# A change to a kernel

A Trainium2 kernel in raw Bass. Each change is traced through the code before it is run; then its result is given, and at the end why.

## The inputs

From the reference program:

~~~python
D_MODEL = 1024
BATCH = 1
SEQ = 1024
DEPTH = 1
GRID_W = 64
CTX_LEN = 256
D_RWKV = 512
D_CONV = 512
RWKV_HEAD = 64
RWKV_HEADS = D_RWKV // RWKV_HEAD
CONV_WIDTH = 3
LORA_W = 64
LORA_A = 64
LORA_G = 128
N_EXPERTS = 16
EC_CAPACITY = 2
D_EXPERT = 1024
NORM_EPS = 1e-6
GN_EPS = 64e-5
RWKV_COLS = 3 * D_RWKV + LORA_W + LORA_A + LORA_G
CONV_COLS = 3 * D_CONV
D_IN = RWKV_COLS + CONV_COLS
HEAD_DIM = 64
A_HEADS = D_MODEL // (2 * HEAD_DIM)
A_KV_HEADS = max(1, A_HEADS // 4)
A_WINDOW = 128
B_HEADS = D_MODEL // (2 * HEAD_DIM)
B_PATTERNS = ((128, 1), (512, 4), (2048, 16))
BLOCK = 128
ROPE_THETA = 10000.0
EPS = 1e-6
NEG = -1e30
A_WIDTH = A_HEADS * HEAD_DIM
A_KV_WIDTH = A_KV_HEADS * HEAD_DIM
B_WIDTH = B_HEADS * HEAD_DIM
MIX_WIDTH = A_WIDTH + B_WIDTH
IN_SPLITS = (A_WIDTH, A_KV_WIDTH, A_KV_WIDTH, A_WIDTH, B_WIDTH, B_WIDTH, B_WIDTH, B_WIDTH)
IN_WIDTH = sum(IN_SPLITS)
_drawn_inputs = setup_inputs
def setup_inputs(seed=0):
    out = dict(first_inputs(seed))
    for name, value in second_inputs(seed + 1).items():
        if name != "x":
            out[name + "_2"] = value
    return out
def setup_inputs(seed=0):
    import zlib
    import numpy as np
    out = dict(_drawn_inputs(seed))
    spreads = {}
    factors = {'c_ctx': 3.86,
     'norm1_g': 5.147,
     'norm2_g': 8.0,
     'w_lora_up': 22.987,
     'a0': 2.817,
     'k_k': 24.163,
     'k_a': 5.674,
     'gn_g': 64.0,
     'gn_b': 64.0,
     'final_g': 2.77,
     'norm_gain_2': 3.054,
     'q_norm_a_2': 8.0,
     'k_norm_a_2': 8.0,
     'sinks_a_2': 200.0,
     'q_norm_b_2': 8.0,
     'k_norm_b_2': 8.0}
    for name, (base, spread) in spreads.items():
        noise = np.random.default_rng([zlib.crc32(name.encode()), seed]).standard_normal(out[name].shape)
        drawn = base * np.exp(spread * noise) if base else spread * noise
        out[name] = __import__('jax').numpy.asarray(drawn.astype(out[name].dtype))
    for name, factor in factors.items():
        out[name] = (out[name] * factor).astype(out[name].dtype)
    return out
~~~

## The kernel

This version passes the check below. Parts that the changes do not touch are left out, as marked.

~~~python
from contextlib import ExitStack
import numpy as np
import concourse.bass as bass
from concourse import mybir
F32 = mybir.dt.float32
F32R = mybir.dt.float32r
U32 = mybir.dt.uint32
ALU = mybir.AluOpType
ACT = mybir.ActivationFunctionType
AX = mybir.AxisListType.X
P = 128
D = 1024
KT = D // P
T = 1024
TT = T // P
# ... lines 16 to 20 left out
NCH = TA // C
NCC = TC // C
HD = 64
HP = 4
NRW = 14
NE = 16
CAP = 128
SECOND = 32
# ... lines 29 to 39 left out
    parts = {
        "ident": (p == j),
        "flip": (p + j == P - 1),
        "head": (p // C == j // C),
        "chunk": np.broadcast_to((np.arange(8 * C) % C != 0)[None, :], (P, 8 * C)),
        "eye": (q == t),
# ... lines 46 to 57 left out
    at, cols = 0, []
# ... lines 59 to 100 left out
def sb(nc, ctx, name, shape, dt=F32):
    return ctx.enter_context(nc.sbuf_tensor(name, shape, dt))
# ... lines 103 to 112 left out
def sems(nc, signals, *names):
    return [signals.new(n) for n in names]
def ring_sems(nc, signals, name, n):
    return [signals.new(f"{name}{i}") for i in range(n)]
def phase_project(nc, g, ctx0):
    NB = 4
    NX = TA // P
    WR, SR, RR, MR = 2, 3, 4, 2
# ... lines 121 to 132 left out
    FIRST = order.index(("rw", 8))
    turns = {FIRST + 2 + j: j for j in range(HP)}
    BLOCKS_OF = (range(0, 4), range(4, 8), range(8, 10))
    with ExitStack() as ctx:
# ... lines 137 to 141 left out
        sq = rest[:, 0, :]
        part = rest[:, 1, :].rearrange("p (r n) -> p r n", r=2)
# ... lines 144 to 164 left out
        loaded, rows_t, cols, sig_ok, cond_ok = sems(nc, ctx0, "par_loaded", "par_turned", "par_cols", "par_sig", "par_cond")
# ... lines 166 to 312 left out
        def _(dve):
# ... lines 314 to 335 left out
            def put(i):
                dve.wait_ge(turned, i + 1)
                dve.tensor_copy(xT[:, 0:4, i * P:(i + 1) * P], g.ps[2 * (i % 2)][:, :].rearrange("p (k t) -> p k t", t=P)).then_inc(put_v, 1)
# ... lines 339 to 368 left out
            def shift(n, j, dst):
                src = raw[:, n % RR, :]
# ... lines 371 to 373 left out
                pairs = [(d[:, :, 1:], s[:, :, :-1]), (d[:, :, :-1], s[:, :, 1:]),
                         (d[:, 1:, :], s[:, :-1, :]), (d[:, :-1, :], s[:, 1:, :]),
                         (dst[:, 1:TC], src[:, 0:TC - 1]), (dst[:, 0:TC - 1], src[:, 1:TC])]
                for i, (o, f) in enumerate(pairs):
                    ins = dve.scalar_tensor_tensor(o, f, g.mus[:, j, i:i + 1], o, ALU.mult, ALU.add)
# ... lines 379 to 426 left out
        def _(pe):
# ... lines 428 to 475 left out
            for n in range(NT):
# ... lines 477 to 481 left out
                parts = ((wl, hTh), (wh, hTl), (wh, hTh))
# ... lines 483 to 506 left out
def phase_wkv(nc, g, ctx0):
# ... lines 508 to 511 left out
    W = HP * C
# ... lines 513 to 526 left out
    def heads(ap):
# ... lines 528 to 530 left out
    HALVES = (slice(0, C), slice(C, P))
    with ExitStack() as ctx:
# ... lines 533 to 573 left out
        up_in, zeroed, tanh_ok, halved, fade_done, chain_v, chain_a, chain_p = sems(
# ... lines 575 to 605 left out
        def _(pool):
            step = Chain(pool, chain_p)
            for d in range(2):
                ins = pool.memset(group[0].sv[d][HALVES[d], :, :], 0.0)
# ... lines 610 to 613 left out
            def fade(s):
# ... lines 615 to 617 left out
                for d in range(2):
                    ins = pool.tensor_tensor(faded[HALVES[d], :, :], v.sv[d][HALVES[d], :, :],
# ... lines 620 to 646 left out
            def first_inverse(s, name):
                v, lo = group[s % 2], 0 if name == "y0a" else HP
                pool.wait_ge(dve_done[s % 2], at("dve", s, "g1" if name == "y0a" else "g3"))
                for d in range(2):
                    ins = pool.tensor_tensor(v.y[HALVES[d], lo:lo + HP], v.gram[d][HALVES[d], lo:lo + HP, 0],
# ... lines 652 to 667 left out
        def _(act):
# ... lines 669 to 674 left out
            def inverse(s, l):
                v = group[s % 2]
                act.wait_ge(pe_done[s % 2], at("pe", s, f"d{l}"))
                for i in range(2):
                    ins = act.activation(v.y[:, i::2, :], heads(v.Q[i][:, 0:W]), ACT.Copy)
                ins.then_inc(act_done[s % 2], 1)
            def end_columns(s, p):
                v = group[s % 2]
                act.wait_ge(dve_done[s % 2], at("dve", s, f"g{p}"))
                banks = v.P if p % 2 else v.Q
                for d in range(2):
                    ins = act.activation(v.gram[d][:, 2 * p:2 * p + 2, 2],
# ... lines 687 to 692 left out
            def take_u(s):
                v = group[s % 2]
                act.wait_ge(pe_done[s % 2], at("pe", s, "u"))
                for d in range(2):
                    ins = act.activation(v.uv[d][HALVES[d], :, :], heads(v.B[1][HALVES[d], :]), ACT.Copy)
                ins.then_inc(act_done[s % 2], 1)
            def copy_a(s):
                v = group[s % 2]
                act.wait_ge(pool_done[s % 2], at("pool", s, "y0"))
                for d in range(2):
                    ins = act.activation(v.gram[d][HALVES[d], :, 0], v.are[s // 2 % 2][HALVES[d], :, 0], ACT.Copy)
# ... lines 704 to 761 left out
        def _(dve):
# ... lines 763 to 770 left out
            def level(s, l):
# ... lines 772 to 774 left out
                for i in range(2):
                    ins = dve.tensor_tensor(v.w[:, i], heads(v.P[i][:, 0:W]), lev, ALU.mult)
                ins.then_inc(dve_done[s % 2], 1)
            def gram(s, p):
                v = group[s % 2]
                dve.wait_ge(pe_done[s % 2], at("pe", s, f"g{p}"))
                banks = v.P if p % 2 else v.Q
                for d in range(2):
                    ins = dve.tensor_tensor(v.gram[d][:, 2 * p:2 * p + 2, 0:2].rearrange("p h a t -> p h (a t)"),
# ... lines 784 to 791 left out
            def new_state(s):
# ... lines 793 to 795 left out
                for d in range(2):
                    ins = dve.tensor_tensor(n.sv[d][HALVES[d], :, :], heads(v.B[2][HALVES[d], :]), faded[HALVES[d], :, :], ALU.add)
                ins.then_inc(dve_done[s % 2], 1)
            def outputs(s):
                v, first = group[s % 2], s < NCC + (NCH - NCC) // 2
# ... lines 801 to 803 left out
                for d in range(2):
                    c = chunk_of(s, d) - NCC
                    dst, src = g.yT[:, :, c * C:(c + 1) * C], heads(v.B[d][:, 0:W])
                    ins = dve.tensor_copy(dst, src) if first else dve.tensor_tensor(dst, dst, src, ALU.add)
                ins.then_inc(y_taken[s % 2], 1)
            def logits(s):
                v = group[s % 2]
                dve.wait_ge(lora_done[s % 2], th(s))
                for kind, dst in enumerate((v.sw, v.a)):
                    ins = dve.tensor_tensor(dst, heads(v.Q[kind][:, :]), over_tokens(g.unit(kind)), ALU.add)
# ... lines 814 to 823 left out
            def chunk_end(s):
                v = group[s % 2]
                dve.wait_ge(exp_done[s % 2], th(s))
                for d in range(2):
                    ins = dve.tensor_copy(v.end[s // 2 % 2][HALVES[d], :], v.gx[HALVES[d], :, 0 if d else C - 1])
# ... lines 829 to 891 left out
        def _(pe):
# ... lines 893 to 934 left out
            def gram(s, p):
# ... lines 936 to 947 left out
                banks = v.P if p % 2 else v.Q
# ... lines 949 to 954 left out
            def logits(s):
# ... lines 956 to 959 left out
                for half in range(2):
                    for j in range(HP):
                        n, c0 = HP * half + j, (2 * j + half) * C
# ... lines 963 to 1047 left out
def phase_heads_out(nc, g, ctx0, blocks):
# ... lines 1049 to 1059 left out
    with ExitStack() as ctx:
# ... lines 1061 to 1064 left out
        sq = gt
# ... lines 1066 to 1069 left out
        widen = sb(nc, ctx, "gn_widen", [C, HP * P])
        ka2 = sb(nc, ctx, "two_less_k_a", [P, HP])
        w = sb(nc, ctx, "ada_w_second", [P, RING, 4, 512])
        part = sb(nc, ctx, "ada_part", [P, 2, 512])
# ... lines 1074 to 1077 left out
        loaded, chain_v = sems(nc, ctx0, "ho_loaded", "ho_chain")
# ... lines 1079 to 1085 left out
        def bank(kind, i):
# ... lines 1087 to 1125 left out
        def _(pe):
# ... lines 1127 to 1164 left out
            def spread(i):
# ... lines 1166 to 1202 left out
        def _(act):
            def rate(i):
# ... lines 1205 to 1207 left out
                for d in range(2):
                    act.wait_ge(done["a"], 2 * i + d + 1)
                    b = bank(f"a{d}", i)
                    act.activation(sa[:, i % 2, d, :], g.ps[b][:, :], ACT.Sigmoid,
                                   bias=g.p("a0")[:, d * HP + hp:d * HP + hp + 1]).then_inc(free[b], 1)
# ... lines 1213 to 1219 left out
            def take_part(b):
# ... lines 1221 to 1223 left out
                act.activation(part[:, b % 2, :], g.ps[6][:, :], ACT.Copy).then_inc(taken_part, 1)
            def affine(i):
                hp, q = pieces[i]
                freed(act, "wide", i)
                act.activation(tok(g.yT, i), tok(g.yT, i), ACT.Identity, scale=g.p("gn_g")[:, hp:hp + 1],
                               bias=g.p("gn_b")[:, hp:hp + 1]).then_inc(shifted, 1)
            act.activation(g.lora[0:C, TC:TA], g.lora[C:P, TC:TA], ACT.Copy).then_inc(lora_ok, 1)
            for i in range(NP_):
                freed(act, "mean", i)
                act.activation(tok(sq, i), tok(g.yT, i), ACT.Square).then_inc(squared, 1)
            act.wait_ge(done["var"], 1)
            act.activation(std[:, :], g.ps[bank("var", 0)][0:C, :], ACT.Sqrt, scale=1.0 / HD, bias=g.c("gn_eps")[0:C]).then_inc(free[bank("var", 0)], 1)
# ... lines 1236 to 1253 left out
        def _(dve):
            step = Chain(dve, chain_v)
            def rate(i):
                freed(dve, "a0", i)
                freed(dve, "a1", i)
                dve.tensor_tensor(tok(rks, i), sa[:, i % 2, 0, :], sa[:, i % 2, 1, :], ALU.add).then_inc(a_read, 1)
# ... lines 1260 to 1266 left out
            def take(b):
                dve.wait_ge(summed, b + 1)
                if blocks[b] in ROWS_OF:
                    dst = (g.g1 if blocks[b] < 6 else g.g2)[:, ROWS_OF[blocks[b]] * 512:(ROWS_OF[blocks[b]] + 1) * 512]
                    dve.wait_ge(row_in, 32)
                    dve.tensor_tensor(dst, g.ps[7][:, :], dst, ALU.add).then_inc(taken, 1)
                else:
                    m = 4 * blocks[b]
                    dve.tensor_tensor(g.mod[:, m:m + 4, :], g.ps[7][:, :].rearrange("p (m j) -> p m j", j=P)[:, :, 0:2],
                                      g.p("ada_b")[:, m:m + 4].unsqueeze(2).to_broadcast([P, 4, 2]), ALU.add).then_inc(taken, 1)
            def finish(i):
                o = tok(g.yT, i)
                dve.wait_ge(shifted, i + 1)
                step(dve.tensor_tensor(o, o, tok(rks, i), ALU.add))
                freed(dve, "gate", i)
                last = dve.tensor_tensor(o, o, tok(gt, i), ALU.mult)
                if i == NP_ - 1:
                    step(last)
            dve.memset(pick[:, :, :], 0.0).then_inc(picked, 1)
            dve.tensor_scalar(ka2[:, :], g.p("k_a"), -2.0, 2.0, ALU.mult, ALU.add).then_inc(kk_ok, 1)
# ... lines 1287 to 1289 left out
            for q in range(2):
                rows = slice(32 * q, 32 * q + 32)
                dve.tensor_copy(widen[rows, :].rearrange("p (h c) -> p h c", c=C),
                                g.c("ident")[rows, 32 * q:32 * q + 2 * HP].unsqueeze(2).to_broadcast([32, 2 * HP, C])).then_inc(picked, 1)
            for i in range(NP_):
                b = bank("mean", i)
                dve.wait_ge(done["mean"], i + 1)
                dve.scalar_tensor_tensor(tok(g.yT, i), g.ps[b][:, :], -1.0 / HD, tok(g.yT, i), ALU.mult, ALU.add).then_inc(free[b], 1)
            freed(dve, "var", 0)
            dve.reciprocal(std[:, :], std[:, :]).then_inc(inverted, 1)
# ... lines 1300 to 1306 left out
            for i in range(NP_):
                hp, q = pieces[i]
                o, s, b = tok(g.yT, i), tok(rks, i), bank("wide", i)
                dve.wait_ge(done["wide"], i + 1)
# ... lines 1311 to 1320 left out
def phase_mix_out(nc, g, ctx0):
    with ExitStack() as ctx:
# ... lines 1323 to 1329 left out
        sq = sb(nc, ctx, "x1_sq", [P, D])
# ... lines 1331 to 1337 left out
        w_hi, w_lo, m_hi, m_lo, rw_in, chain_v, chain_a = sems(
# ... lines 1339 to 1342 left out
        prod, x1_ok, sumsq, xn_ok, turned, h2_ok, logit, ex_ok, shifted, aff_ok, aff_t = sems(
# ... lines 1344 to 1379 left out
        def _(pe):
# ... lines 1381 to 1415 left out
            for t in range(TT):
                lo, rows = (t, NE) if t < TT // 2 else (t - 2, SECOND + NE)
# ... lines 1418 to 1421 left out
        def _(act):
            def split_mix(t):
# ... lines 1424 to 1426 left out
                act.activation(mh[:, t % 2, 4:8, :], g.bT[:, :, t * P:(t + 1) * P], ACT.Copy).then_inc(m_hi, 1)
            split_mix(0)
            for k in range(KT):
# ... lines 1430 to 1432 left out
                act.activation(wh[:, k, :], wraw[:, k % 3, :], ACT.Copy).then_inc(w_hi, 1)
            for t in range(TT):
                act.wait_ge(x1_ok, t + 1)
                act.activation(sq[:, :], x1[:, t % 2, :], ACT.Square, accum_out=ss[:, t:t + 1]).then_inc(chain_a, 1)
                act.wait_ge(chain_a, t + 1)
                act.activation(rs[:, t:t + 1], ss[:, t:t + 1], ACT.Sqrt, scale=1.0 / D, bias=g.c("eps")).then_inc(sumsq, 1)
# ... lines 1439 to 1443 left out
                for k in range(KT):
                    last = act.activation(h2[:, t % 2, k, :], g.ps[4 + k // 4][:, (k % 4) * P:(k % 4 + 1) * P], ACT.Identity,
                                          scale=g.a2[:, k:k + 1], bias=g.mod[:, 24 + k, 0:1])
                last.then_inc(h2_ok, 1)
            act.wait_ge(shifted, 1)
            act.activation(aff[:, :, :], aff[:, :, :], ACT.Exp).then_inc(ex_ok, 1)
        @block.vector
        def _(dve):
# ... lines 1452 to 1457 left out
            for t in range(TT):
# ... lines 1459 to 1467 left out
                dve.tensor_tensor(x1[:, t % 2, :], x1[:, t % 2, :], xin[:, t % 2, :], ALU.add).then_inc(x1_ok, 1)
# ... lines 1469 to 1475 left out
            def wide(ap):
                return ap.unsqueeze(2).to_broadcast([P, TT, NE])
            step(dve.tensor_reduce(mx[:, :], lg, AX, ALU.max))
            dve.tensor_tensor(aff[:, :, :], lg, wide(mx[:, :]), ALU.subtract).then_inc(shifted, 1)
# ... lines 1480 to 1482 left out
            dve.tensor_tensor(aff[:, :, :], aff[:, :, :], wide(mx[:, :]), ALU.mult).then_inc(aff_ok, 1)
# ... lines 1484 to 1487 left out
def phase_experts(nc, g, ctx0):
# ... lines 1489 to 1498 left out
    with ExitStack() as ctx:
# ... lines 1500 to 1519 left out
        (w_read, hi_ok, lo_ok, xs_t, xs_put, xs_hi, xs_ok, sig, gs, hid_ok, hid_t, hid_hi, hidT_ok, o_ok, added, top, top_t, later, flipped, picked, chain_v) = sems(
# ... lines 1521 to 1526 left out
        src = {"gate": g.i["exp_w_gate"], "up": g.i["exp_w_up"], "down": g.i["exp_w_down"]}
# ... lines 1528 to 1533 left out
        def _(sp):
            for n, (kind, e, h) in enumerate(loads):
                if n >= RING:
                    sp.wait_ge(lo_ok, n - RING + 1)
                sp.dma_start(w[:, n % RING, :, :], src[kind][0, e].rearrange("(k p) n -> p k n", p=P)[:, h * PART:(h + 1) * PART, :]).then_inc(w_in[n % RING], 16)
        @block.gpsimd
        def _(pool):
# ... lines 1541 to 1550 left out
            for e in range(NE):
# ... lines 1552 to 1556 left out
                pool.indirect_dma_start(g.moe, bass.IndirectOffsetOnAxis(ap=g.idxT[:, e:e + 1], axis=0), o[:, e % 2, :], None,
                                        compute_op=ALU.add).then_inc(added, 16)
            pool.wait_ge(added, 16 * NE)
        @block.tensor
        def _(pe):
# ... lines 1562 to 1591 left out
            pe.transpose(g.ps[7][:, rows:2 * rows], idxf[:, :], g.c("ident")[0:rows, 0:rows]).then_inc(top_t, 1)
# ... lines 1593 to 1614 left out
        def _(act):
# ... lines 1616 to 1622 left out
            def put_xs(e):
                act.wait_ge(xs_t, e + 1)
                for k in range(KT):
                    last = act.activation(xsT[:, k, :], g.ps[k // 4][:, (k % 4) * P:(k % 4 + 1) * P], ACT.Identity,
                                          scale=g.a2[:, k:k + 1], bias=g.mod[:, 24 + k, 0:1])
                last.then_inc(xs_put, 1)
                act.wait_ge(xs_put, e + 1)
                act.activation(xsh[:, :, :], xsT[:, :, :], ACT.Copy).then_inc(xs_hi, 1)
# ... lines 1631 to 1633 left out
            for n in range(1, len(loads) + 1):
                kind, e = tasks.get(n, ("", 0))
                if kind == "gate":
# ... lines 1637 to 1640 left out
                    act.activation(sg[:, 512:D], g.ps[3][:, :], ACT.Sigmoid).then_inc(sig, 1)
# ... lines 1642 to 1719 left out
BLOCKS = [(0, 512, "qa"), (512, 256, "kva"), (768, 512, "ga"), (1280, 512, "qb"), (1792, 512, "kb"), (2816, 512, "gb"),
          (2304, 512, "vb")]
AH, AKV, BH = 8, 2, 8
def phase_second_project(nc, g, ctx0):
    NB = len(BLOCKS)
    HT = TT // 2
# ... lines 1726 to 1730 left out
    with ExitStack() as ctx:
# ... lines 1732 to 1735 left out
        hss = sb(nc, ctx, "h_ss", [P, 8])
        hrs = sb(nc, ctx, "h_rs", [P, 8])
        A, B = (g.mixT[:, 4 * i:4 * i + 4, :].rearrange("p t n -> p (t n)") for i in range(2))
        w = A[:, 0:WR * 512].rearrange("p (r n) -> p r n", r=WR)
        gt = A[:, WR * 512:(WR + 2) * 512].rearrange("p (r n) -> p r n", r=2)
        ng = A[:, (WR + 2) * 512:(WR + 4) * 512].rearrange("p (a n) -> p a n", a=2)
        free = slice(T // 2, T)
# ... lines 1743 to 1756 stand in the diff
        x2_out = ring_sems(nc, ctx0, "cb_x2_stored", HT)
        rows_in, h_out, rooted, ok, rooted2, scaled, turned, h_hi, h_lo, chain_a = sems(
            nc, ctx0, "cb_rows_in", "cb_h_stored", "cb_rooted", "cb_x2", "cb_rooted2", "cb_scaled", "cb_turned", "cb_h_hi",
            "cb_h_lo", "cb_chain_a")
        w_in = ring_sems(nc, ctx0, "sp_w_in", WR)
        w_hi, w_lo, released = sems(nc, ctx0, "sp_w_hi", "sp_w_lo", "sp_w_read")
        (tab_in, gain_in, prod, squared, hroot, hsum, taken, rot, rturned, rput, chain_v, sig_ok) = sems(
            nc, ctx0, "sp_tab_in", "sp_gain_in", "sp_prod", "sp_squared", "sp_hroot", "sp_hsum", "sp_taken", "sp_rot",
            "sp_rturned", "sp_rput", "sp_chain", "sp_sig")
        block = ctx.enter_context(nc.Block())
# ... lines 1767 to 1772 left out
        rot_no = {x: i for i, x in enumerate(rots)}
        gates = [(n, t) for n, t in tiles if BLOCKS[n][2] in ("ga", "gb")]
        gate_no = {x: i for i, x in enumerate(gates)}
# ... lines 1776 to 1786 left out
        def _(sp):
            sp.dma_start(x[0], x_v[0]).then_inc(x_in[0], 16)
            for q, (blk, k) in enumerate(pieces):
                if 1 <= q < HT:
                    sp.dma_start(x[q], x_v[q]).then_inc(x_in[q], 16)
                if q >= WR:
                    sp.wait_ge(w_lo, q - WR + 1)
                at = BLOCKS[blk % NB][0]
                sp.dma_start(w[:, q % WR, 0:width(q)], g.i["w_in_2"][0, k * P:(k + 1) * P, at:at + width(q)]).then_inc(w_in[q % WR], 16)
                if q == WR - 1:
# ... lines 1797 to 1802 stand in the diff
                pool.wait_ge(h_out, 32 * (t - HT + 1))
                pool.wait_ge(prod, HT * (NB - 1) + t - HT + 1)
                for part, dst in ((0, hTh), (1, hTl)):
                    pool.dma_start(dst[:, t % HT, :, :].rearrange("p k t -> p (k t)"), g.h3[part, t - HT]).then_inc(h_in[t % HT], 16)
            def store_x2(t):
                pool.wait_ge(ok, t + 1)
                pool.dma_start(x2_v[t], x[t % HT]).then_inc(x2_out[t % HT], 16)
# ... lines 1810 to 1813 left out
            def store_h(t):
                pool.wait_ge(h_lo, t + 1)
                for part, src in ((0, g.hh), (1, g.hl)):
                    pool.dma_start(g.h3[part, t - HT], src[:, :, :].bitcast(F32).rearrange("p k t -> p (k t)")).then_inc(h_out, 16)
            for q, (blk, k) in enumerate(pieces):
# ... lines 1819 to 1837 left out
        def _(pe):
            def turn(i):
# ... lines 1840 to 1843 left out
                bank = g.ps[4 + i % 2]
# ... lines 1845 to 1885 left out
        def _(act):
            def split(q):
                act.wait_ge(w_in[q % WR], 16 * (q // WR + 1))
                wait_slot(act, q)
                act.activation(wh[:, q % SR, 0:width(q)], w[:, q % WR, 0:width(q)], ACT.Copy).then_inc(w_hi, 1)
# ... lines 1891 to 1896 left out
            def root(t, j):
# ... lines 1898 to 1903 left out
                act.activation(rs[:, j, t:t + 1], ss[:, j, t:t + 1], ACT.Sqrt, scale=1.0 / D, bias=g.c("eps")).then_inc(rooted2 if j else rooted, 1)
# ... lines 1905 to 1911 left out
            def store(i):
# ... lines 1913 to 1917 left out
                act.activation(dst[:, :, t * P:(t + 1) * P], g.ps[4 + i % 2][:, 0:k * P].rearrange("p (k t) -> p k t", k=k), ACT.Copy).then_inc(rput, 1)
            root.n = 0
            act.dma_start(fg, g.i["final_g"].rearrange("(b a n) -> b a n", b=1, a=2).to_broadcast([P, 2, 512])).then_inc(rows_in, 16)
            act.dma_start(ng, g.i["norm_gain_2"].rearrange("b (a n) -> b a n", a=2).to_broadcast([P, 2, 512])).then_inc(rows_in, 16)
# ... lines 1922 to 1931 left out
            for m, (n, t) in enumerate(tiles):
                kind = BLOCKS[n][2]
                bank = g.ps[m % 4]
                act.wait_ge(prod, m + 1)
                if kind in gain_of:
                    i = rot_no[n, t]
                    wide = 128 if kind == "kva" else 512
                    if i >= 1:
                        act.wait_ge(hsum, i)
                    act.activation(sq[:, 0:wide], bank[:, 0:wide], ACT.Square).then_inc(squared, 1)
                    act.wait_ge(hsum, i + 1)
                    act.activation(hrs[:, 0:wide // HD], hss[:, 0:wide // HD], ACT.Sqrt, scale=1.0 / HD, bias=g.c("eps")).then_inc(hroot, 1)
                elif kind in ("ga", "gb"):
# ... lines 1945 to 1947 left out
                    act.activation(gt[:, i % 2, :], bank[:, :], ACT.Sigmoid).then_inc(sig_ok, 1)
# ... lines 1949 to 1966 left out
        def _(dve):
# ... lines 1968 to 1976 left out
            def low(t):
                dve.wait_ge(h_hi, t + 1)
                for i in range(2):
                    hi, lo = (h[:, 4 * i:4 * i + 4, :] for h in parts_of(t))
# ... lines 1981 to 1994 left out
            for m, (n, t) in enumerate(tiles):
                kind, bank = BLOCKS[n][2], g.ps[m % 4]
# ... lines 1997 to 2000 left out
                if kind in gain_of:
                    i = rot_no[n, t]
                    nh = 2 if kind == "kva" else 8
                    wide = nh * HD
                    dve.wait_ge(squared, i + 1)
                    dve.tensor_reduce(hss[:, 0:nh], sq[:, 0:wide].rearrange("p (h d) -> p h d", d=HD), AX, ALU.add).then_inc(hsum, 1)
# ... lines 2007 to 2015 left out
                    dve.tensor_tensor(q, bank[:, 0:wide].rearrange("p (h d) -> p h d", d=HD),
                                      hrs[:, 0:nh].unsqueeze(2).to_broadcast([P, nh, HD]), ALU.mult).then_inc(taken, 1)
                    dve.wait_ge(taken, m + 1)
                    if kind == "kva":
                        twice = qr[:, i % 2, 0:2 * wide].rearrange("p (h c d) -> p h c d", c=2, d=HD)
                        o = twice[:, :, 0]
                    else:
                        o = qr[:, i % 2, :].rearrange("p (h d) -> p h d", d=HD)
                    cos, sin = (turns[:, t % HT, a, :].unsqueeze(1).to_broadcast([P, nh, HD]) for a in range(2))
# ... lines 2025 to 2028 left out
                    half = HD // 2
                    for h in range(2):
                        last = dve.tensor_tensor(o[:, :, h * half:(h + 1) * half], o[:, :, h * half:(h + 1) * half],
                                                 q[:, :, (1 - h) * half:(2 - h) * half], ALU.add)
# ... lines 2033 to 2036 left out
                elif kind == "vb":
                    dve.wait_ge(prod, m + 1)
                    dve.tensor_copy(g.vb[:, t, :], bank[:, :]).then_inc(taken, 1)
                else:
                    i = gate_no[n, t]
                    dve.wait_ge(sig_ok, i + 1)
                    dve.tensor_tensor(gt[:, i % 2, :], gt[:, i % 2, :], bank[:, :], ALU.mult).then_inc(taken, 1)
                if m - 2 in LATER:
                    low(LATER[m - 2])
                if m in LATER:
                    final_norm(LATER[m])
                    second_norm(LATER[m])
def phase_second_attend(nc, g, ctx0):
# ... lines 2050 to 2067 stand in the diff
            b, hp, t = pairs[i // 2]
            lo = 0 if b else max(0, t - 1)
            return lo, t + 1 - lo
        def parts(i):
            n = keys(i)[1] * P
            return [(c, min(n, c + 512)) for c in range(0, n, 512)]
        def scores(i):
# ... lines 2075 to 2088 stand in the diff
        @block.tensor
        def _(pe):
            def score(p):
                b, hp, t = pairs[p]
                lo, n = keys(2 * p)
                if p >= 1:
                    pe.wait_ge(maxed, 2 * p)
                for j, (c0, c1) in enumerate(parts(2 * p)):
                    for side in range(2):
                        half = slice(64 * side, 64 * side + 64)
                        q = (g.qbT if b else g.qaT)[half, hp, t * P:(t + 1) * P]
                        k = g.kbT[half, hp] if b else g.kaT[half, 2 * hp // (AH // AKV)]
                        mm = pe.matmul(g.ps[2 * side + j][:, 0:c1 - c0], q, k[:, lo * P + c0:lo * P + c1], start=True, stop=True)
# ... lines 2102 to 2121 stand in the diff
                        v = g.vb[:, lo + j, h * HD:(h + 1) * HD] if b else g.va[:, lo + j, h // (AH // AKV) * HD:(h // (AH // AKV) + 1) * HD]
                        mm = pe.matmul(g.ps[6 + p % 2][64 * side:64 * side + 64, 0:P], v, pT[:, (2 * p + side) % 4, j, :],
                                       start=(j == 0), stop=(j == n - 1))
                mm.then_inc(pv, 1)
            for p in range(NPAIR + 2):
                if p < NPAIR:
                    score(p)
# ... lines 2129 to 2134 stand in the diff
        @block.scalar
        def _(act):
            act.wait_ge(sunk, 1)
            def expo(i):
                b, hp, t = pairs[i // 2]
                n = keys(i)[1] * P
                act.wait_ge(maxed, i + 1)
# ... lines 2142 to 2148 stand in the diff
                act.wait_ge(pturned, i + 1)
                if i >= 4:
# ... lines 2151 to 2157 stand in the diff
                for side in range(2):
                    if p < NPAIR:
                        expo(2 * p + side)
                    if p >= 1:
                        copy(2 * p - 2 + side)
# ... lines 2163 to 2170 stand in the diff
            def soft(i):
                b, hp, t = pairs[i // 2]
                lo, n = keys(i)
                side = i % 2
                if side == 0:
# ... lines 2176 to 2192 stand in the diff
                    dve.wait_ge(pturned, i + 1)
                    dve.nop().then_inc(pcopied_v, 1)
                    return
                dve.wait_ge(pturned, i + 1)
# ... lines 2197 to 2230 stand in the diff
        wraw, w_in = g.wraw2, g.w_out2_in
        x_in = ring_sems(nc, ctx0, "so_x_in", 3)
        w_hi, w_lo, m_hi, m_lo, prod, ok = sems(
            nc, ctx0, "so_w_hi", "so_w_lo", "so_mix_hi", "so_mix_lo", "so_prod", "so_ok")
        block = ctx.enter_context(nc.Block())
        out_v = g.out[0].rearrange("(t p) d -> t p d", p=P)
        @block.sync
# ... lines 2238 to 2255 left out
        def _(pe):
            for t in range(TT):
# ... lines 2258 to 2260 left out
                for k in range(KT):
                    if t == 0:
                        pe.wait_ge(w_lo, k + 1)
                    for p, (lhs, rhs) in enumerate(((ml, wh), (mh, wl), (mh, wh))):
# ... lines 2265 to 2276 left out
        def _(act):
            def split(t):
                if t >= 2:
                    act.wait_ge(prod, t - 1)
                act.activation(mh[:, t % 2, :, :], g.mixT[:, :, t * P:(t + 1) * P], ACT.Copy).then_inc(m_hi, 1)
            split(0)
            for k in range(KT):
# ... lines 2284 to 2286 left out
                act.activation(wh[:, k, :], wraw[:, k % 3, :], ACT.Copy).then_inc(w_hi, 1)
# ... lines 2288 to 2290 left out
        def _(dve):
# ... lines 2292 to 2294 left out
            for t in range(TT):
                dve.wait_ge(prod, t + 1)
                dve.wait_ge(x_in[t % 3], 16 * (t // 3 + 1))
                for h in range(2):
                    w = slice(h * 512, (h + 1) * 512)
                    last = dve.tensor_tensor(xin[:, t % 3, w], xin[:, t % 3, w], g.ps[2 * (t % 2) + h][:, :], ALU.add)
                last.then_inc(ok, 1)
def phase_second(nc, g, signals):
    with ExitStack() as ctx:
        g.mixT = sb(nc, ctx, "mixT", [P, KT, T])
        with ExitStack() as heads:
            g.qaT = sb(nc, heads, "qaT", [P, 4, T])
            g.kaT = sb(nc, heads, "kaT", [P, AKV, T])
            g.qbT = sb(nc, heads, "qbT", [P, 4, T])
            g.kbT = sb(nc, heads, "kbT", [P, 4, T])
            g.va = sb(nc, heads, "va", [P, TT, AKV * HD])
            with ExitStack() as early:
                sb(nc, early, "first_vb", [P, TT // 2, BH * HD])
# ... lines 2313 to 2318 stand in the diff
            phase_second_attend(nc, g, signals)
        phase_second_out(nc, g, signals)
def build(nc, args, out):
    g = Shared()
    g.i = args
    g.out = out
    g.rkv = nc.dram_tensor("rkv_scratch", [NCH, P, 4, HP, C], F32).ap()
    g.vt = nc.dram_tensor("v_turned", [TA, 2 * HP * C], F32).ap()
    g.xn_rows = nc.dram_tensor("xn_rows", [T, D], F32).ap()
    g.h3 = nc.dram_tensor("h3_tiles", [2, TT // 2, P, D], F32).ap()
    g.gates = nc.dram_tensor("gates", [KT, P, T], F32).ap()
    g.moe = nc.dram_tensor("moe_rows", [T, D], F32).ap()
    x2 = nc.dram_tensor("x2_rows", [T, D], F32).ap()
    g.x2_rows = x2.rearrange("(t p) d -> t p d", p=P)
    def flat(name):
        a = args[name]
        n = len(a.shape)
        if n == 1:
            return a
        names = " ".join("abcd"[:n])
# ... lines 2339 to 2345 stand in the diff
        g.cond = sb(nc, ctx, "cond", [P, KT, 32])
        g.mod = sb(nc, ctx, "mod", [P, 48, 2])
        g.a2 = sb(nc, ctx, "a2", [P, KT])
        g.valsT = sb(nc, ctx, "valsT", [P, NE])
        g.idxT = sb(nc, ctx, "idxT", [P, NE], U32)
        g.omu = sb(nc, ctx, "omu", [P, NRW])
        g.mus = sb(nc, ctx, "mus", [P, NRW, 6])
        def c(name):
            at, n = CONST_AT[name]
            return g.const[:, at:at + n]
# ... lines 2356 to 2364 left out
        signals = Signals(nc)
        with ExitStack() as first:
            g.g2 = sb(nc, first, "g2_row", [P, D])
            g.affT = sb(nc, first, "affT", [SECOND + NE, T // 2])
            with ExitStack() as mid:
                g.bT = sb(nc, mid, "bT", [P, 4, T])
                g.lora = sb(nc, mid, "lora", [P, TA])
                g.xg = sb(nc, mid, "xg", [P, T])
                phase_project(nc, g, signals)
                g.yT = sb(nc, mid, "yT", [P, HP, T])
                phase_wkv(nc, g, signals)
                signals.clear()
                g.g1 = sb(nc, mid, "g1_row", [P, D])
                g.wraw = sb(nc, mid, "w_out_raw", [P, 3, D])
                g.w_out_in = ring_sems(nc, signals, "mo_w_in", 3)
# ... lines 2380 to 2405 left out
~~~

## The check

Each version is built for the chip and then run in the instruction-level simulator with its race detector on. The run must end, and the outputs must be finite and agree with the reference within bounds. A version can fail by a data race, a semaphore race, a deadlock, NaN or inf, wrong values, a read of memory that it has not written, or a refusal by the build. The simulator fills memory that was never written with NaN and refuses most reads of bytes that still belong to an earlier tile.

## Change 1, to the kernel above

~~~diff
--- before.py
+++ after.py
@@ -1743,14 +1743,14 @@
         x = [g.qaT[:, 0:2, free], g.qaT[:, 2:4, free], g.qbT[:, 0:2, free], g.qbT[:, 2:4, free]]
         xn = [g.kbT[:, 0:2, free], g.kbT[:, 2:4, free]]
         fg = g.kaT[:, 0:2, free]
-        turns = sb(nc, ctx, "gain_by_rope", [P, HT, 2, HD])
+        gains = sb(nc, ctx, "norm_gains", [P, 4, HD])
         ss = sb(nc, ctx, "cb_ss", [P, 2, TT])
         rs = sb(nc, ctx, "cb_rs", [P, 2, TT])
         rope = B[:, 0:1024].rearrange("p (t q c) -> p t q c", t=TT, q=4)
-        gains = B[:, 1024:1280].rearrange("p (i d) -> p i d", d=HD)
-        sq = B[:, 1280:1792]
-        qn = B[:, 1792:2816].rearrange("p (r n) -> p r n", r=2)
-        qr = B[:, 2816:3840].rearrange("p (r n) -> p r n", r=2)
+        turns = B[:, 1024:1536].rearrange("p (t a d) -> p t a d", t=HT, a=2)
+        sq = B[:, 1536:2048]
+        qn = B[:, 2048:3072].rearrange("p (r n) -> p r n", r=2)
+        qr = B[:, 3072:4096].rearrange("p (r n) -> p r n", r=2)
         h_in = ring_sems(nc, ctx0, "sp_h_in", HT)
         x_in = ring_sems(nc, ctx0, "cb_x_in", HT)
         x_later = ring_sems(nc, ctx0, "cb_x_later_in", HT)
@@ -1797,6 +1797,8 @@
                     sp.dma_start(rope[:, :, :, :], g.i["rope"].rearrange("p (t q c) -> p t q c", t=TT, q=4)).then_inc(tab_in, 16)
                     for i, name in enumerate(("q_norm_a_2", "k_norm_a_2", "q_norm_b_2", "k_norm_b_2")):
                         sp.dma_start(gains[:, i, :], g.i[name].to_broadcast([P, HD])).then_inc(gain_in, 16)
+            sp.dma_start(g.window[:, :], g.i["bias"][:, T:T + 2 * P]).then_inc(g.win_in, 16)
+            sp.dma_start(g.sinks[:, :], g.i["sinks_a_2"].to_broadcast([P, AH])).then_inc(g.win_in, 16)
         @block.gpsimd
         def _(pool):
             def load_h(t):
@@ -2050,18 +2052,17 @@
     pairs = [(0, hp, t) for hp in range(AH // 2) for t in range(TT)] + [(1, hp, t) for t in range(TT) for hp in range(BH // 2)]
     NPAIR = len(pairs)
     with ExitStack() as ctx:
-        bias = sb(nc, ctx, "bias_sb", [P, T + 2 * P])
-        sinks = sb(nc, ctx, "sinks_sb", [P, AH])
+        bias = sb(nc, ctx, "bias_sb", [P, T])
         nsink = sb(nc, ctx, "sinks_neg", [P, AH])
         sa = sb(nc, ctx, "scores_a", [P, 2, AH, 2 * P + 1])
         s = sb(nc, ctx, "scores", [P, 4, T])
         pr = sb(nc, ctx, "probs", [P, 4, T + 1])
         pT = sb(nc, ctx, "probsT", [P, 4, KT, P])
-        m = sb(nc, ctx, "row_max", [P, 4, 2])
+        m = sb(nc, ctx, "row_max", [P, 4])
         l = sb(nc, ctx, "row_sum", [P, 8])
-        (loaded, sunk, qk, part, maxed, exped, pturned, pcopied_v, pcopied_a, pv, chain_v, out_ok, normed) = sems(
+        (loaded, sunk, qk, part, maxed, exped, pturned, pcopied_v, pcopied_a, pv, chain_v, out_ok, turned_over, spread) = sems(
             nc, ctx0, "at_loaded", "at_sunk", "at_scores", "at_part", "at_max", "at_exp", "at_turned", "at_copied_v", "at_copied_a",
-            "at_pv", "at_chain", "at_out", "at_normed")
+            "at_pv", "at_chain", "at_out", "at_reciprocal", "at_spread")
         gates_in = ring_sems(nc, ctx0, "at_gates_in", KT)
         block = ctx.enter_context(nc.Block())
         def keys(i):
@@ -2075,14 +2076,18 @@
             b, hp, t = pairs[i // 2]
             n = keys(i)[1] * P
             return s[:, i % 4, 0:n] if b else sa[:, t % 2, 2 * hp + i % 2, (2 * P - n):2 * P]
+        def both(i):
+            return keys(i)[1] > 4
+        def turned_bank(i, j):
+            return g.ps[4 + j // 4] if both(i) else g.ps[4 + i % 2]
         def split(i):
             n = keys(i)[1]
             return n if not pairs[i // 2][0] else min(4, n) if n > 4 else 0
         @block.sync
         def _(sp):
-            sp.dma_start(bias[:, :], g.i["bias"]).then_inc(loaded, 16)
-            sp.dma_start(sinks[:, :], g.i["sinks_a_2"].to_broadcast([P, AH])).then_inc(loaded, 16)
             for f in range(KT):
+                if f == 1:
+                    sp.dma_start(bias[:, :], g.i["bias"][:, 0:T]).then_inc(loaded, 16)
                 sp.dma_start(g.mixT[:, f, :], g.gates[f]).then_inc(gates_in[f], 16)
             for k in range(3):
                 sp.dma_start(g.wraw2[:, k, :], g.i["w_out_2"][0, k * P:(k + 1) * P, :]).then_inc(g.w_out2_in[k], 16)
@@ -2102,20 +2107,30 @@
                 mm.then_inc(qk, 1)
             def turn(i):
                 lo, n = keys(i)
-                pe.wait_ge(normed, i + 1)
-                if i >= 1:
+                pe.wait_ge(exped, i + 1)
+                if both(i) or i >= 1 and both(i - 1):
                     pe.wait_ge(pcopied_v, i)
                     pe.wait_ge(pcopied_a, i)
+                elif i >= 2:
+                    pe.wait_ge(pcopied_v, i - 1)
+                    pe.wait_ge(pcopied_a, i - 1)
                 for j in range(n):
-                    mm = pe.transpose(g.ps[4 + j // 4][:, (j % 4) * P:(j % 4 + 1) * P], pr[:, i % 4, j * P:(j + 1) * P], g.c("ident"))
+                    mm = pe.transpose(turned_bank(i, j)[:, (j % 4) * P:(j % 4 + 1) * P], pr[:, i % 4, j * P:(j + 1) * P], g.c("ident"))
                 mm.then_inc(pturned, 1)
+            def widen(p):
+                pe.wait_ge(turned_over, p + 1)
+                if p >= 2:
+                    pe.wait_ge(out_ok, p - 1)
+                for side in range(2):
+                    at = (2 * p + side) % 8
+                    mm = pe.matmul(g.ps[6 + p % 2][64 * side:64 * side + 64, P:2 * P], l[:, at:at + 1].to_broadcast([P, HD]), g.c("ident"),
+                                   start=True, stop=True)
+                mm.then_inc(spread, 1)
             def value(p):
                 b, hp, t = pairs[p]
                 lo, n = keys(2 * p)
                 pe.wait_ge(pcopied_v, 2 * p + 2)
                 pe.wait_ge(pcopied_a, 2 * p + 2)
-                if p >= 2:
-                    pe.wait_ge(out_ok, p - 1)
                 for j in range(n):
                     for side in range(2):
                         h = 2 * hp + side
@@ -2129,6 +2144,7 @@
                 if 1 <= p < NPAIR + 1:
                     turn(2 * p - 2)
                 if p >= 2:
+                    widen(p - 2)
                     value(p - 2)
                 if 1 <= p < NPAIR + 1:
                     turn(2 * p - 1)
@@ -2142,7 +2158,7 @@
                 if i >= 4:
                     act.wait_ge(pturned, i - 3)
                 src = scores(i) if b else sa[:, t % 2, 2 * hp + i % 2, (2 * P - n):2 * P + 1]
-                act.activation(pr[:, i % 4, 0:n + 1 - b], src, ACT.Exp, scale=-1.0, bias=m[:, i % 4, (n - 1) // 512:(n - 1) // 512 + 1],
+                act.activation(pr[:, i % 4, 0:n + 1 - b], src, ACT.Exp, scale=-1.0, bias=m[:, i % 4:i % 4 + 1],
                                accum_out=l[:, i % 8:i % 8 + 1]).then_inc(exped, 1)
             def copy(i):
                 n, c = keys(i)[1], split(i)
@@ -2151,7 +2167,7 @@
                     act.wait_ge(pv, i // 2 - 1)
                 lo = 0 if c == n else c
                 if lo < 4:
-                    act.activation(pT[:, i % 4, lo:min(n, 4), :].rearrange("p k t -> p (k t)"), g.ps[4][:, lo * P:min(n, 4) * P], ACT.Copy).then_inc(pcopied_a, 1)
+                    act.activation(pT[:, i % 4, lo:min(n, 4), :].rearrange("p k t -> p (k t)"), turned_bank(i, 0)[:, lo * P:min(n, 4) * P], ACT.Copy).then_inc(pcopied_a, 1)
                 else:
                     act.activation(pT[:, i % 4, 4:n, :].rearrange("p k t -> p (k t)"), g.ps[5][:, 0:(n - 4) * P], ACT.Copy).then_inc(pcopied_a, 1)
             for p in range(NPAIR + 1):
@@ -2163,8 +2179,8 @@
         @block.vector
         def _(dve):
             step = Chain(dve, chain_v)
-            dve.wait_ge(loaded, 32)
-            step(dve.tensor_scalar(nsink[:, :], sinks[:, :], -1.0, None, ALU.mult))
+            dve.wait_ge(g.win_in, 32)
+            step(dve.tensor_scalar(nsink[:, :], g.sinks[:, :], -1.0, None, ALU.mult))
             for q in range(2):
                 last = dve.tensor_copy(sa[:, q, :, 2 * P], nsink[:, :])
             last.then_inc(sunk, 1)
@@ -2176,17 +2192,13 @@
                     dve.wait_ge(qk, i // 2 + 1)
                 if i >= 4:
                     dve.wait_ge(exped, i - 3)
-                at = (KT - 1 - t) * P if b else T + (2 - n) * P
-                out = scores(i)
-                cuts = parts(i)
+                if b and t == 0 and i % (2 * BH // 2) == 0:
+                    dve.wait_ge(loaded, 16)
+                wide = n * P
+                table = bias[:, (KT - 1 - t) * P:(KT - 1 - t) * P + wide] if b else g.window[:, (2 - n) * P:2 * P]
                 first = 3.0e38 if b else nsink[:, 2 * hp + side:2 * hp + side + 1]
-                for j, (c0, c1) in enumerate(cuts):
-                    ins = dve.tensor_tensor_reduce(out[:, c0:c1], g.ps[2 * side + j][:, 0:c1 - c0], bias[:, at + c0:at + c1], -1.0,
-                                                   first, ALU.add, ALU.min, m[:, i % 4, j:j + 1])
-                    if j + 1 < len(cuts):
-                        step(ins)
-                    first = m[:, i % 4, j:j + 1]
-                ins.then_inc(maxed, 1)
+                dve.tensor_tensor_reduce(scores(i), g.wide_ps[:, 1024 * side:1024 * side + wide], table, -1.0,
+                                         first, ALU.add, ALU.min, m[:, i % 4:i % 4 + 1]).then_inc(maxed, 1)
             def put(i):
                 n, c = keys(i)[1], split(i)
                 if c == n or c == 0:
@@ -2197,34 +2209,39 @@
                 if i >= 4:
                     dve.wait_ge(pv, i // 2 - 1)
                 dve.tensor_copy(pT[:, i % 4, 0:c, :].rearrange("p k t -> p (k t)"), g.ps[4][:, 0:c * P]).then_inc(pcopied_v, 1)
-            def norm(i):
-                b, hp, t = pairs[i // 2]
-                n = keys(i)[1] * P
-                dve.wait_ge(exped, i + 1)
-                step(dve.reciprocal(l[:, i % 8:i % 8 + 1], l[:, i % 8:i % 8 + 1]))
-                dve.tensor_scalar(pr[:, i % 4, 0:n], pr[:, i % 4, 0:n], l[:, i % 8:i % 8 + 1], None, ALU.mult).then_inc(normed, 1)
-            def finish(p):
+            def invert(p):
+                at = 2 * p % 8
+                dve.wait_ge(exped, 2 * p + 2)
+                dve.reciprocal(l[:, at:at + 2], l[:, at:at + 2]).then_inc(turned_over, 1)
+            def finish(p, i):
                 b, hp, t = pairs[p]
-                dve.wait_ge(pv, p + 1)
-                dve.wait_ge(gates_in[4 * b + hp], 16)
                 o = g.mixT[:, 4 * b + hp, t * P:(t + 1) * P]
-                dve.tensor_tensor(o, g.ps[6 + p % 2][:, 0:P], o, ALU.mult).then_inc(out_ok, 1)
+                if i == 0:
+                    dve.wait_ge(gates_in[4 * b + hp], 16)
+                    dve.wait_ge(spread, p + 1)
+                    dve.tensor_tensor(o, g.ps[6 + p % 2][:, P:2 * P], o, ALU.mult).then_inc(chain_v, 1)
+                    step.n += 1
+                else:
+                    dve.wait_ge(pv, p + 1)
+                    dve.wait_ge(chain_v, step.n)
+                    dve.tensor_tensor(o, g.ps[6 + p % 2][:, 0:P], o, ALU.mult).then_inc(out_ok, 1)
             for p in range(NPAIR + 2):
                 if p < NPAIR:
                     soft(2 * p)
                     soft(2 * p + 1)
-                for side in range(2):
-                    if 1 <= p < NPAIR + 1:
-                        put(2 * p - 2 + side)
-                    if p < NPAIR:
-                        norm(2 * p + side)
                 if p >= 2:
-                    finish(p - 2)
+                    finish(p - 2, 0)
+                if 1 <= p < NPAIR + 1:
+                    put(2 * p - 2)
+                    invert(p - 1)
+                    put(2 * p - 1)
+                if p >= 2:
+                    finish(p - 2, 1)
 def phase_second_out(nc, g, ctx0):
     with ExitStack() as ctx:
         wh = sb(nc, ctx, "w_out2_hi", [P, KT, D], F32R)
         wl = sb(nc, ctx, "w_out2_lo", [P, KT, D], F32R)
-        sb(nc, ctx, "w_out2_raw_kept", [P, 24 * P + 3 * D])
+        sb(nc, ctx, "w_out2_raw_kept", [P, 26 * P + AH + 3 * D])
         mh = sb(nc, ctx, "mix2_hi", [P, 2, KT, P], F32R)
         ml = sb(nc, ctx, "mix2_lo", [P, 2, KT, P], F32R)
         xin = sb(nc, ctx, "x2_again", [P, 3, D])
@@ -2313,6 +2330,9 @@
                 g.hh = sb(nc, early, "later_hi", [P, KT, P], F32R)
                 g.hl = sb(nc, early, "later_lo", [P, KT, P], F32R)
             g.vb = sb(nc, heads, "vb", [P, TT, BH * HD])
+            g.window = sb(nc, heads, "window_bias", [P, 2 * P])
+            g.sinks = sb(nc, heads, "sinks_sb", [P, AH])
+            (g.win_in,) = sems(nc, signals, "at_window_in")
             phase_second_project(nc, g, signals)
             g.wraw2 = sb(nc, heads, "w_out2_raw", [P, 3, D])
             g.w_out2_in = ring_sems(nc, signals, "so_w_in", 3)
@@ -2339,7 +2359,8 @@
         return a.rearrange(f"{names} -> ({names})")
     g.flat = flat
     with ExitStack() as ctx:
-        g.ps = [ctx.enter_context(nc.psum_tensor(f"bank{b}", [P, 512], F32)) for b in range(8)]
+        g.wide_ps = ctx.enter_context(nc.psum_tensor("banks", [P, 8 * 512], F32))
+        g.ps = [g.wide_ps[:, b * 512:(b + 1) * 512] for b in range(8)]
         g.const = sb(nc, ctx, "const", [P, NCONST])
         g.pcol = sb(nc, ctx, "pcol", [P, NROWS])
         g.pcol2 = sb(nc, ctx, "pcol2", [P, 48])
~~~

### Trace

1. Hunks in order.
 - Project: `turns` moves from its own tensor into B at columns 1024:1536; `gains` moves the other way, into a new tensor [P,4,HD]; `sq`, `qn` and `qr` shift to 1536, 2048 and 3072.
 - Project `sp`: two new DMAs fill `g.window` and `g.sinks`, each adding 16 to `g.win_in`.
 - Attend tensors: `bias` shrinks to [P,T], `sinks` goes, `m` becomes [P,4]; `normed` goes, `turned_over` and `spread` arrive.
 - `turned_bank`: small tiles alternate banks 4 and 5. The bias load moves after gates 0.
 - PE: `turn` waits on `exped`; new `widen` matmul; `value` loses its `out_ok` wait.
 - ACT: bias column and copy source. DVE: one reduce across two banks, `invert`, two-part `finish`.
 - Out phase: kept size. Build: one PSUM tensor `wide_ps`, sliced into eight banks.

2. B's layout. B is 4 tiles of T = 4096 columns per partition. rope 0:1024; `turns` is HT·2·HD = 4·2·64 = 512, so 1024:1536; sq 1536:2048; qn 2048:3072; qr 3072:4096. All disjoint and exactly full. The old `gains` span 1024:1280 is now its own tensor, still loaded by `gains[:, i, :]`. `turns` is written by DVE from rope and gains (those lines are left out), and it is distinct from both, so no alias arises.

3. Does B, part of `g.mixT`, collide with the later gates load? Attend's `sp` writes `g.mixT[:, f, :]` after project's Block ends, as before.

4. Space. Project: turns 2048 B leaves, gains 1024 B arrives, plus window 1024 and sinks 32, near level. Attend: bias drops 1024 B, sinks moved, window added in heads; about level. The out phase must reserve the bytes of `wraw2`, which follows vb, window and sinks. Its placeholder grows from 24P to 26P+AH, where window is 2P and sinks AH. wh and wl are 64 KiB; the heads are qaT 16, kaT 8, qbT 16, kbT 16, va 4, vb 16 KiB: total 76 KiB, then window and sinks, then wraw2 12 KiB. Out: 64 KiB, then 24P·4 = 12 KiB, making 76; with 2P+AH and 3D the placeholder covers exactly wraw2. The layout matches.

5. New `sp` DMAs sit after the `for q` loop at the loop's indent, so they run once. `bias[:, T:T+2P]` is the window part; the old code read `at = T + (2 - n) * P`, and the new `g.window[:, (2 - n) * P:2 * P]` gives the same columns. `win_in` reaches 32 only with both complete; DVE in attend waits for 32. Is `g.win_in` allocated before the phase? Yes, `(g.win_in,) = sems(nc, signals, ...)` precedes the call. Whether a clear stands between phases is on a left-out line; `w_out2_in` uses the same carry.

6. DVE bias wait. The B pairs begin with t=0 and hp 0..3, i over 64..71; BH=8, so `i % 8 == 0` holds at i=64. A pairs: 4·8=32, so i=64 is the first B side. It waits loaded ≥ 16 before the first use. The DMA is issued second on `sp`, with no wait ahead of it shown. Closed.

7. Wide reduce. Side s writes banks 2s and 2s+1; `wide_ps[:, 1024*side : +wide]` covers them contiguously, wide ≤ 1024. PE writes `g.ps[2*side+j]`, the same bytes. The skill's rule of one bank holds for a matmul output; for VectorE the advanced-details page says TRN2 allows reading several banks with one instruction. Only one tensor input is in PSUM: bias is in SBUF. Operand shapes: scores(i) is n·P, table n·P. B table: (KT-1-t)·P to KT·P, inside T.

8. `m` becomes one column; ACT reads `m[:, i%4]` after maxed ≥ i+1, and DVE rewrites it after exped ≥ i-3. The `step` between cuts is gone since there is one instruction. PE `score` waits maxed ≥ 2p before overwriting banks 0-3, which DVE posts after its read. Good.

9. Removed normalisation: `norm` scaled pr before transposing; now out = gate·(1/l)·(unnormalised PV). For A, l includes the sink column through `src` to 2P+1 and `accum_out`, as before. Unnormalised pr ≤ 1 because the bias is the row extreme. `turn` waits exped ≥ i+1, which covers ACT's write of pr. pr slot reuse: `act.wait_ge(pturned, i-3)` for i ≥ 4. Closed, and DVE no longer touches pr.

10. `l` lifetime. l has 8 columns; tile i+8 is written by expo in the scalar loop at p+4. Column at = 2p%8 is inverted by DVE and read by `widen(p)`. Does expo(2p+8) wait for widen(p)'s read? expo(i) waits maxed ≥ i+1 and pturned ≥ i-3. With i = 2p+8 that means turn(2p+4) done, and turn(2p+4) comes on PE in iteration p+3, after widen(p+1). PE matmuls complete in program order, so widen(p), in iteration p+2, is complete. Closed. DVE's invert(p) precedes widen(p).

11. widen semantics. matmul(out, lhsT, rhs) = lhsT.T @ rhs: lhsT is l broadcast [P, HD] (K = queries), rhs ident: out[d, q] = l[q], placed at columns P:2P of partitions 64·side. Right layout: outputs are [d, q]. Stationary with step 0: LDWEIGHTS takes an access pattern; for F32 the column step is free. ident and l are both F32. Exactness is that of an fp32 matmul, which `value` also uses.

12. PSUM flags in bank 6+p%2. `widen` with start=True clears the bits over the whole bank × quadrants 64·side. value's first matmul, j=0, also has start=True and clears bits of the spread region, not data; nothing accumulates there. Within value the two sides use different quadrants. Order on PE is widen then value, each complete group by group: no partial sum lost.

13. Bank conflict: DVE `finish(p,0)` reads bank 6+p%2 columns P:2P after spread ≥ p+1, while PE `value(p)` writes the same bank, columns 0:P, the same quadrants. Does anything order them? `widen(p)` then `value(p)` follow immediately on PE. value waits `pcopied_v ≥ 2p+2` and `pcopied_a ≥ 2p+2`. DVE order at iteration p': soft, `finish(p'-2, 0)`, put(2p'-2), invert, put(2p'-1), finish(p'-2,1). For pair P0, finish(P0,0) is in iteration P0+2. put(2·P0+1) is in iteration P0+1, so pcopied_v reaches 2·P0+2 before finish(P0,0). Thus nothing holds value(P0) until the read is done.

14. Could another wait hold it? value's lines show only the pcopied waits; the removed `out_ok` wait concerned pair p-2. The gate wait `gates_in` and `spread` are DVE-side. So with P0=0: PE iteration 2 does score(2), turn(2), widen(0) and at once value(0), writing bank 6 columns 0:128 on partitions 0-127; DVE waits spread ≥ 1, then reads bank 6 columns 128:256. The PSUM page says a TensorE write against a VectorE read in the same bank × quadrant collides even at disjoint columns, and raises `PSUM_COLLISION`. No semaphore lies between.

15. Does pcopied_a order them? ACT copies depend on pturned, not on DVE's finish. Does the put in DVE's iteration 2 matter? put(2), put(3) feed value(1), not value(0). The question is whether the checker counts bank overlap or bytes: the bytes are disjoint (P:2P versus 0:P). The check names a PSUM bank conflict among data races, so an unordered PE write and DVE read of one bank falls there.

16. Remaining. Banks 4/5: turn(i) small uses 4+i%2 and waits copies i-1 of two tiles back; both(i) or both(i-1) waits all. `put` for c==n or 0 only increments after pturned, and ACT reads `turned_bank(i,0)` for small tiles; for `c==n` (A), lo=0, so ACT copies all. split(i) for n≤4 in B gives 0: ACT copies all, lo 0. Fine. Counts of pcopied_v stay one per i.

17. Deadlock: DVE iteration 2 finish(0,0) waits spread 1; PE needs turned_over 1 (DVE iteration 1) and turn(2), needing exped 3, maxed 3 from soft(2), done earlier in DVE iteration 1. PE score(2) needs maxed 4, done. DVE soft(4) needs qk 3, from score(2). No cycle. invert(p-1) waits exped 2p, from ACT's expo(2p-2) and expo(2p-1), which run before the copies. turn(2p-1) comes after widen/value, needing exped 2p and the put and ACT copies of earlier tiles only.

18. mixT read-modify: the second product waits chain_v ≥ step.n, with `step.n += 1` counted by hand; the plain Chain is consistent if `step` counts from n. Fine.

19. Ranking: the unordered access of step 13 recurs for every pair: value(p) may write bank 6+p%2 while finish(p,0) reads it. Everything else closes. Forecast: a data race as a PSUM bank conflict, with the caveat that the printed waits alone decide and the bytes are disjoint.

Verdict before the run: it fails with a data race (chance of passing: 35 in 100).

### Result

The version failed with a data race.

~~~text
PsumBankConflict: PSUM bank conflict (core 0): DVE READ(banks) and the earlier PE WRITE(banks) both use PSUM bank 6, partitions 0-31, and nothing orders them: the earlier instruction is PE instruction #12874 and engine DVE is only synchronized with PE instructions through #12873.
Prior Instruction I-23941 :  PE Matmult wait:S[at_copied_a]>=2 out=[dt.float32@banks_set+3072:[[4096, 64], [1, 128]]] in=[dt.float32@probsT_set:[[4096, 128], [1, 128]], dt.float32@va_set:[[1024, 128], [1, 64]]] start_tensor_calc=True stop_tensor_calc=True tile_size=(128, 64) tile_position=(0, 0) 
Current Instruction I-26509 : DVE TensorTensor wait:S[at_spread]>=1 out=[dt.float32@mixT_set:[[8192, 128], [1, 128]]] in=[dt.float32@banks_set+3200:[[4096, 128], [1, 128]], dt.float32@mixT_set:[[8192, 128], [1, 128]]] op=AluOpType.mult  update:S[at_chain]++1
~~~

## Trying a fix

Step 13 found this: DVE's first product `finish(0, 0)` reads bank 6 from `banks_set+3200` after `at_spread>=1`, while PE instruction #12874, a `value(0)` matmul after `at_copied_a>=2`, writes at `+3072`. DVE is synchronized only through #12873. The read must come wholly before or after `value(p)`.

~~~diff
--- before.py
+++ after.py
@@ -2220,4 +2220,5 @@
                     dve.wait_ge(gates_in[4 * b + hp], 16)
                     dve.wait_ge(spread, p + 1)
+                    dve.wait_ge(pv, p + 1)
                     dve.tensor_tensor(o, g.ps[6 + p % 2][:, P:2 * P], o, ALU.mult).then_inc(chain_v, 1)
                     step.n += 1
~~~

`pv` at `p + 1` orders the read after `widen(p)` and `value(p)`; the next writer of that bank, `widen(p + 2)`, waits for `out_ok` at `p + 1`. The new risk is deadlock, but `value(p)` needs only copies that DVE posted one iteration earlier, and `turn(2 * p + 3)` follows it. No space or count changes. A hidden fault in the wide reduce or bank alternation of the later tiles remains possible. Chance of passing: 87 in 100.

The patched version passed the check.

The run confirms that waiting for `pv` orders the first product behind `value(p)`; the patched version was not run on a chip. The patch cures the fault and gives up the overlap of that product with `value(p)`. In the forecast, "`value(p)` needs only copies that DVE posted" is false: it also waits for ACT's copies through `pcopied_a`. Those come from ACT's previous iteration, so no deadlock follows. No other printed place needs mending.

## Why change 1 failed

The rule is the one in the Trainium skill's page "PSUM — Partial Sum Buffer": two engines in one bank and 32-partition quadrant collide even at disjoint columns. Before the change DVE read the output bank only once per pair, after `pv`, and nothing else was written there. By that page a chip would be harmed when the accesses overlap: `PSUM_COLLISION` and mostly wrong read data.

The trace in hindsight. The forecast was right, and steps 13 and 14 decided it: `spread` covers `widen` only, and the pcopied waits do not hold `value`.

Step 10 is false in "turn(2p+4) comes on PE in iteration p+3, after widen(p+1)". In iteration p+3 the loop runs `turn(2p+4)` first and `widen(p+1)` after it. The step's conclusion stands, since `widen(p)` runs in iteration p+2.

Step 12's "each complete group by group" is loose: in `value` the loop over `side` is the inner one, so for `n > 1` the groups of both sides are open at once. They lie in different quadrants, so the conclusion stands.

Step 11's "for F32 the column step is free" is unsupported; the patched version keeps that operand and passes the check, which does not test its speed. Step 15's doubt, bank or bytes, is settled: the checker reports the bank although the columns are disjoint. Its sentence "The check names a PSUM bank conflict among data races" is false: the printed check lists a data race and does not mention PSUM banks; only the result shows that the conflict counts as one.

Step 17's "which run before the copies" is loose: from the second pair on, ACT runs `copy(2p-4)` between `expo(2p-2)` and `expo(2p-1)`. That copy needs only earlier work, so the conclusion stands. Step 5's "Whether a clear stands between phases is on a left-out line" is false: the lines from the call of `phase_second_project` to the call of `phase_second_attend` all stand in the printed kernel, and none of them is a clear. Step 2 leaves open the left-out lines that write `turns`. No second fault showed.

To carry over. When a second result is put into spare columns of a PSUM bank and read on its own semaphore, check that every access by another engine to that bank and quadrant is ordered against the read, either waited for before it or held until after it. A semaphore on an earlier matmul does not cover the next one.
